# A change to a kernel

A Trainium2 kernel in raw Bass for eight cores. Each change is traced through the code before it is run; then its result is given, and at the end why.

## The inputs

From the reference program:

~~~python
D_MODEL = 1024
BATCH = 8
SEQ = 2048
DEPTH = 4
GRID_W = 64
CTX_LEN = 256
HEAD_DIM = 64
MIX_HALF = D_MODEL // 2
N_Q_HEADS = MIX_HALF // HEAD_DIM
KV_GROUP = 4
N_KV_HEADS = N_Q_HEADS // KV_GROUP
WINDOW = 128
ATTN_BLOCK = 128
AX_DIM = HEAD_DIM // 2
ROPE_BASE = 10000.0
POOL_WIDTH = MIX_HALF
POOL_WINDOWS = (2, 4, 8, 16)
N_POOL_GROUPS = len(POOL_WINDOWS)
POOL_GROUP = POOL_WIDTH // N_POOL_GROUPS
CONV_WIDTH = 31
MLP_HIDDEN = 4 * D_MODEL
Q_WIDTH = N_Q_HEADS * HEAD_DIM
KV_WIDTH = N_KV_HEADS * HEAD_DIM
IN_WIDTH = POOL_WIDTH + Q_WIDTH + 2 * KV_WIDTH
N_EVEN = (DEPTH + 1) // 2
N_ODD = DEPTH // 2
NORM_EPS = 1e-6
NEG_LOGIT = -1e30
kernel_name = 'hybrid_pool_swa_conformer_dit'
def setup_inputs(seed: int = 0) -> dict:
    key = jax.random.key(seed)
    ks = jax.random.split(key, 24)
    f32 = jnp.float32
    D = D_MODEL
    def nrm(k, shape, s):
        return jax.random.normal(k, shape, f32) * s
    return {
        'x': nrm(ks[0], (BATCH, SEQ, D), 1.0),
        'c': nrm(ks[1], (BATCH, D), 1.0),
        'ctx': nrm(ks[2], (BATCH, CTX_LEN, D), 1.0),
        'c_ctx': nrm(ks[3], (D,), 1.0),
        'w_mod': nrm(ks[4], (DEPTH, D, 6 * D), 0.5 * D ** -0.5),
        'b_mod': nrm(ks[5], (DEPTH, 6 * D), 0.02),
        'norm1_g': 1.0 + nrm(ks[6], (DEPTH, D), 0.02),
        'norm2_g': 1.0 + nrm(ks[7], (DEPTH, D), 0.02),
        'mix_w_in': nrm(ks[8], (N_EVEN, D, IN_WIDTH), D ** -0.5),
        'pool_w': nrm(ks[9], (N_EVEN, N_POOL_GROUPS, POOL_GROUP, POOL_GROUP), POOL_GROUP ** -0.5),
        'pool_scale': 1.0 + nrm(ks[10], (N_EVEN, POOL_WIDTH), 0.02),
        'attn_sink': nrm(ks[11], (N_EVEN, N_Q_HEADS), 0.5),
        'mix_w_out': nrm(ks[12], (N_EVEN, POOL_WIDTH + Q_WIDTH, D), (POOL_WIDTH + Q_WIDTH) ** -0.5),
        'conv_w_pw1': nrm(ks[13], (N_ODD, D, 2 * D), D ** -0.5),
        'conv_w_dw': nrm(ks[14], (N_ODD, CONV_WIDTH, D), CONV_WIDTH ** -0.5),
        'conv_b_dw': nrm(ks[15], (N_ODD, D), 0.02),
        'conv_ln_g': 1.0 + nrm(ks[16], (N_ODD, D), 0.02),
        'conv_ln_b': nrm(ks[17], (N_ODD, D), 0.02),
        'conv_w_pw2': nrm(ks[18], (N_ODD, D, D), D ** -0.5),
        'mlp_w1': nrm(ks[19], (DEPTH, D, MLP_HIDDEN), D ** -0.5),
        'mlp_w2': nrm(ks[20], (DEPTH, MLP_HIDDEN, D), MLP_HIDDEN ** -0.5),
        'final_g': 1.0 + nrm(ks[21], (D,), 0.02),
    }
~~~

## The kernel

This version passes the check below. Parts that the changes do not touch are left out, as marked.

~~~python
import numpy as np
from contextlib import ExitStack
import concourse.bass as bass
import concourse.mybir as mybir
from concourse.bass_utils import run_bass_kernel_spmd
F32 = mybir.dt.float32
BF16 = mybir.dt.bfloat16
ALU = mybir.AluOpType
AF = mybir.ActivationFunctionType
D = 1024
S = 2048
L = 256
NT = S + L
DEPTH = 4
EVB = -300
# ... lines 16 to 19 left out
CONVW = 31
HALF = 15
GL = 32
GC = GL + S + 64
GW = GC + L + 32
# ... lines 25 to 32 left out
class Sched:
# ... lines 34 to 38 left out
            self.E[n] = Eng(n, stack.enter_context(nc.semaphore("s_" + n)))
# ... lines 40 to 47 left out
    def _deps(self, eng, reads, writes):
        deps = {}
        def add(e, c):
# ... lines 51 to 80 left out
            eng.q.append(("wait", e.sem, c))
# ... lines 82 to 192 left out
        self.parts = parts
        self.size = size
        self.view = view
        self.slot = None
# ... lines 197 to 202 left out
    def k(self, i=0):
        return (self, i)
    def keys(self):
        return [(self, i) for i in range(self.parts)]
# ... lines 207 to 282 left out
class Rec:
# ... lines 284 to 291 left out
    def add(self, eng, emit, reads, writes, cost, dma=None, table=None, bias=0, soft=(), hold=(), pieces=1):
# ... lines 293 to 298 left out
        o.cost = cost
        o.dma = dma
        o.pieces = pieces
# ... lines 302 to 321 left out
        for s_ in soft:
# ... lines 323 to 388 left out
    def schedule(self):
# ... lines 390 to 474 left out
        while done < len(ops) or ev:
# ... lines 476 to 531 left out
            for o in batch:
                if o is None:
                    continue
                if type(o) is list:
                    for vb in o[0].bufs:
                        vb.left -= 1
                        if vb.left == 0:
                            for j in range(vb.size):
                                vb.pool.free[vb.slot + j] = True
# ... lines 541 to 546 left out
                if type(o) is tuple and len(o) == 3:
                    dqs[0 if o[0].eng == "sp" else 1].append(o)
# ... lines 549 to 558 left out
                for s_ in o.succ:
                    s_.npred -= 1
                    lat = LATPE if (o.eng != "pe" and s_.eng == "pe") else 0.0
                    s_.ready = max(s_.ready, now + lat)
                    if s_.npred == 0:
                        seq += 1
                        if s_.ready <= now + 1e-9:
                            for vb in s_.bufs:
                                vb.hot = True
                            heap_push(ready[s_.eng], (s_.prio, s_.i))
# ... lines 569 to 576 stand in the diff
    return GL + t0 if t0 < S else GC + t0 - S
def build(info=None):
    due = None
    best = None
    for _ in range(PASSES):
        got = {}
        _build(got, due, True)
        if best is None or got["total"] < best[0]:
            best = (got["total"], due)
        due = got["due"]
    return _build(info, best[1], False)
def _build(info, due, dry):
    nc = bass.Bass("TRN2", target_bir_lowering=False, dynamic_dma_scratch_size=4096)
    dt_in = {}
    def din(name, shape):
        dt_in[name] = nc.dram_tensor(name, list(shape), F32, kind="ExternalInput").ap()
        return dt_in[name]
    xp = din("xp", [128, 8 * NT])
    vecd = din("vecp", [128, sum(n for _, n in VEC_LAYOUT)])
    w_mod = din("w_mod", [DEPTH * 12, 128, 4096])
    w_kv = din("w_kv", [2, 128, 2048])
    w_q = din("w_q", [2, 128, 4096])
    w_u = din("w_u", [2, 128, 4096])
# ... lines 600 to 614 stand in the diff
        X = [SB("X%d" % t, [128, 8, TN[t]], F32) for t in range(5)]
        H = [SB("H%d" % t, [128, 8, TN[t]], BF16) for t in range(5)]
        WR = [SB("wr%d" % i, [128, 4096], BF16) for i in range(NSLOT)]
        nvec = sum(n for _, n in VEC_LAYOUT)
        VEC = SB("VEC", [128, nvec], F32)
        MODV2 = [SB("MODV%d" % i, [128, 96], F32) for i in range(2)]
        AB2 = [SB("AB%d" % i, [128, 64], F32) for i in range(2)]
        SC = SB("SC", [128, 16], BF16)
# ... lines 623 to 633 stand in the diff
        CMEAN = CONSTB[:, 544:672]
        CSQ = CONSTB[:, 672:800]
        voff = {}
        o_ = 0
        for nm, n in VEC_LAYOUT:
            voff[nm] = o_
            o_ += n
        def vec(nm, a, b):
            return VEC[:, voff[nm] + a: voff[nm] + b]
# ... lines 643 to 649 left out
        class Layout:
            def __init__(self, top=False):
                self.lo = 0
                self.hi = ARENA_W - GLOBAL_W
                self.top = top
                self.mine = []
            def pool(self, name, count, words, reserve=1, strict=False):
                slots = []
                for _ in range(count):
                    if self.top:
                        self.hi -= words
                        slots.append((self.hi, self.hi + words))
                    else:
                        slots.append((self.lo, self.lo + words))
                        self.lo += words
                assert self.lo <= self.hi, ("arena", name, self.lo, self.hi)
                p = Pool(name, slots, min(reserve, count - 1), strict)
                for i, (a, b) in enumerate(slots):
                    for (q, j, c, d) in arena_live:
                        if c < b and a < d and q not in self.mine:
                            p.blockers[i].append((q, j))
                for i, (a, b) in enumerate(slots):
                    arena_live.append((p, i, a, b))
                self.mine.append(p)
                R.pools.append(p)
                return p
        GLOBAL_W = 0
        NF, NB = 6, 3
# ... lines 678 to 680 left out
        f_p = gl.pool("f", NF, 512, 1)
# ... lines 682 to 687 left out
        def buf(pool, name, view, parts=1):
            return VBuf(pool, name, parts, 1, view)
# ... lines 690 to 741 left out
        def c_dve(n, kind="tt"):
            if kind == "stt":
                return (n + 124) / 960.0
            if kind == "2x":
                return (n / 2 + 66) / 960.0
            return (n + 66) / 960.0
        def ACT(func, f, reads, writes, n, ptr=0, soft=(), bias=0):
            tab = {"Exp": "exp", "Ln": "exp", "Sigmoid": "sig", "Silu": "silu", "Tanh": "silu"}.get(func)
            fn = {"Exp": AF.Exp, "Ln": AF.Ln, "Silu": AF.Silu, "Tanh": AF.Tanh, "Copy": AF.Copy, "Sigmoid": AF.Sigmoid,
                  "Identity": AF.Identity, "Square": AF.Square, "Relu": AF.Relu}[func]
            def emit(Sd):
                out, in_, kw = f()
                Sd.op("act", "activation", (out, in_, fn), kw, phys(reads), phys(writes))
            return R.add("act", emit, reads, writes, c_act(n, ptr), table=tab, soft=soft, bias=bias)
        def DVE(meth, f, reads, writes, cost, eng="dve", bias=0, hold=()):
            def emit(Sd):
                Sd.op(eng, meth, f(), None, phys(reads), phys(writes))
            return R.add(eng, emit, reads, writes, cost, bias=bias, hold=hold)
        def PE(f, reads, writes, cost, bias=0, hold=(), dst=()):
            def emit(Sd):
                lst = f()
                n_ = len(lst)
                for i_, (out, lhsT, rhs, st_, sp_, rd, wr) in enumerate(lst):
                    Sd.mm(out, lhsT, rhs, st_, sp_, phys(rd), phys(wr), i_ == n_ - 1)
            return R.add("pe", emit, reads, writes, cost, bias=bias, hold=hold, soft=R.after(dst))
        def DMA(q, chan, f, reads, writes, nbytes, cost=None, soft=(), bias=0, pieces=1):
            def emit(Sd):
                ch = chan() if callable(chan) else chan
                Sd.dmas(q, Sd.chan(ch), f(), phys(reads), phys(writes))
            return R.add(q, emit, reads, writes, cost if cost is not None else (0.55 if q == "pool" else 0.4), dma=nbytes, soft=soft, bias=bias, pieces=pieces)
        MMC = 0.2157
        def slab(src, cols=4096):
            vb = VBuf(wpool, "w", 1, 1, "w")
            step = cols // WSPLIT
            DMA("pool", lambda: "w%d" % vb.slot, lambda: [(vb.ap[:, i * step:(i + 1) * step], src[:, i * step:(i + 1) * step]) for i in range(WSPLIT)],
                [], vb.keys(), 128 * cols * 4, cost=0.52 * WSPLIT, pieces=WSPLIT)
            return vb
        def hk(t):
            return [k for c in range(8) for k in hc_(t, c)]
        def hc_(t, c):
            return [("H", t, c)] if c < 4 else [("H", t, c, b) for b in range(TN[t] // 128)]
        def hq(t, nl):
            return [("H", t, c, nl) for c in range(4, 8)]
# ... lines 785 to 791 stand in the diff
        ACT("Silu", lambda: (SC[:, :], vec("cvec", 0, 16), {}), VK, [("sc",)], 16)
        def load_x(t, after=()):
            DMA("sp", "x%d" % t, lambda: [(X[t][:, :, :], xp[:, 8 * T0[t]:8 * (T0[t] + TN[t])].rearrange("p (c n) -> p c n", c=8))],
                list(after), [("X", t, c) for c in range(8)], 128 * 8 * TN[t] * 4)
        def mod_slab(l, j, bias=0):
            lb = l % 2
            w = slab(w_mod[l * 12 + j])
            pb = ps("pmod")
            def f():
                lst = []
                wv = w.ap.rearrange("p (k n) -> p k n", k=8)
                for jj in range(4):
                    for k in range(8):
                        lst.append((pb.ap[:, jj * 2:jj * 2 + 2], wv[:, k, jj * 128:(jj + 1) * 128], SC[:, k * 2:k * 2 + 2], k == 0, k == 7,
                                    w.keys() + [("sc",)], pb.keys()))
                return lst
            PE(f, w.keys() + [("sc",)], pb.keys(), 32 * 0.025)
            mv = MODV2[lb][:, :].rearrange("p (j s) -> p j s", s=2)
            bm = vec("bmod", l * 48, (l + 1) * 48)
            DVE("tensor_tensor", lambda: (mv[:, 4 * j:4 * j + 4, :], pb.ap[:, 0:8].rearrange("p (j s) -> p j s", s=2),
                                          bm[:, 4 * j:4 * j + 4].unsqueeze(2).broadcast_to([128, 4, 2]), ALU.add),
                pb.keys() + VK, [("modv", lb, j)], 0.2)
            nrm = {3: 0, 9: 1}.get(j)
            if nrm is not None:
                g = vec("n1g" if nrm == 0 else "n2g", l * 8, (l + 1) * 8)
# ... lines 817 to 821 left out
                sh = mv[:, (3 * nrm) * 8:(3 * nrm + 1) * 8, :]
                for s_ in range(2):
                    DVE("scalar_tensor_tensor", lambda s_=s_: (ab[:, nrm, 0, :, s_], scv[:, :, s_], 1.0, g, ALU.add, ALU.mult),
# ... lines 825 to 829 left out
        def gate(l, which, c, s_):
            q = ((3 * which + 2) * 8 + c) * 2 + s_
            return MODV2[l % 2][:, q:q + 1]
# ... lines 833 to 836 left out
        def rstd_chain(pa, n, comb, func_out):
            pass
        def norm(t, l, nrm):
            n = TN[t]
            s_ = 1 if t == 4 else 0
            for c2 in range(4):
                ACT("Square", lambda c2=c2: (H[t][:, 2 * c2:2 * c2 + 2, :], X[t][:, 2 * c2:2 * c2 + 2, :], {}),
                    [("X", t, 2 * c2), ("X", t, 2 * c2 + 1)], hc_(t, 2 * c2) + hc_(t, 2 * c2 + 1), 2 * n)
            pa = ps("pst", parts=4, zone=1)
            def f():
                return [(pa.ap[32 * (c % 4):32 * (c % 4) + 32, 0:n], ONES[:, :], H[t][:, c, :], c < 4, c >= 4,
                         hc_(t, c) + [("ones",)], [pa.k(c % 4)]) for c in range(8)]
            PE(f, hk(t) + [("ones",)], pa.keys(), 0.55 * n / 512)
            hi = buf(b_p, "hi", "bf")
            s2 = buf(b_p, "s2", "bf")
            ACT("Copy", lambda: (hi.ap[:, 0:n], pa.ap[:, 0:n], {}), pa.keys(), hi.keys(), n, bias=EVB)
            DVE("scalar_tensor_tensor", lambda: (s2.ap[:, 0:n], hi.ap[:, 0:n], vec("negm", 0, 1), pa.ap[:, 0:n], ALU.mult, ALU.add),
                hi.keys() + pa.keys() + VK, s2.keys(), c_dve(n, "stt"), bias=EVB)
            pb = ps("prs")
            PE(lambda: [(pb.ap[:, 0:n], COMB, s2.ap[:, 0:n], True, True, s2.keys() + CK, pb.keys())], s2.keys() + CK, pb.keys(), MMC * n / 512)
            rst = buf(f_p, "rst", "f")
            ACT("Ln", lambda: (rst.ap[:, 0:n], pb.ap[:, 0:n], {"bias": EPST[:, 0:1], "scale": 1.0}), pb.keys() + [("eps",)], rst.keys(), n, 1)
            ACT("Exp", lambda: (rst.ap[:, 0:n], rst.ap[:, 0:n], {"scale": -0.5}), rst.keys(), rst.keys(), n)
            for c in range(8):
                tm = buf(f_p, "tmp", "f")
                if l is None:
                    DVE("scalar_tensor_tensor", lambda c=c, tm=tm: (tm.ap[:, 0:n], X[t][:, c, :], vec("fing", c, c + 1), rst.ap[:, 0:n], ALU.mult, ALU.mult),
                        [("X", t, c)] + rst.keys() + VK, tm.keys(), c_dve(n, "stt"))
                    DMA("sp", lambda tm=tm: "o%d" % tm.slot, lambda c=c, tm=tm: [(outp[:, 8 * T0[t] + c * n:8 * T0[t] + (c + 1) * n], tm.ap[:, 0:n])],
                        tm.keys(), [("out", t, c)], 128 * n * 4)
                else:
                    DVE("scalar_tensor_tensor", lambda c=c, tm=tm: (tm.ap[:, 0:n], X[t][:, c, :], abv(l, nrm, 0, c, s_), rst.ap[:, 0:n], ALU.mult, ALU.mult),
# ... lines 869 to 875 stand in the diff
                pb = ps("po")
                sl = slabs_[oc // 4]
                def f(oc=oc, pb=pb, sl=sl):
                    wv = sl.ap.rearrange("p (k n) -> p k n", k=8)
# ... lines 880 to 886 stand in the diff
            hid_p = lay.pool("hid", 3, 1024)
            last_l = l == DEPTH - 1
            for e_ in range(8):
                wa = slab(w1[l * 8 + e_])
                wb = slab(w2[l * 8 + e_])
                hids = {}
                def stage1(t):
                    n = TN[t]
                    hb = buf(hid_p, "hid", "bf", parts=4)
                    hids[t] = hb
                    for hc in range(4):
                        pb = ps("ph")
                        def f(hc=hc, pb=pb, wa=wa):
                            wv = wa.ap.rearrange("p (k n) -> p k n", k=8)
                            return [(pb.ap[:, 0:n], wv[:, k, hc * 128:(hc + 1) * 128], H[t][:, k, :], k == 0, k == 7,
                                     wa.keys() + hc_(t, k), pb.keys()) for k in range(8)]
                        r = buf(f_p, "rb", "f")
                        PE(f, wa.keys() + hk(t), pb.keys(), 8 * MMC * n / 512, hold=[hb, r])
                        ACT("Relu", lambda pb=pb, r=r: (r.ap[:, 0:n], pb.ap[:, 0:n], {}), pb.keys(), r.keys(), n, bias=EVB)
                        DVE("tensor_tensor", lambda hc=hc, r=r: (hb.ap[:, hc * 512:hc * 512 + n], r.ap[:, 0:n], r.ap[:, 0:n], ALU.mult),
                            r.keys(), [hb.k(hc)], c_dve(n), bias=EVB)
                def stage2(t):
                    n = TN[t]
                    s_ = 1 if t == 4 else 0
                    hb = hids[t]
                    for oc in range(8):
                        pb = ps("pm")
                        def f(oc=oc, pb=pb, wb=wb):
                            wv = wb.ap.rearrange("p (k n) -> p k n", k=4)
                            return [(pb.ap[:, 0:n], wv[:, kk, oc * 128:(oc + 1) * 128], hb.ap[:, kk * 512:kk * 512 + n], kk == 0, kk == 3,
                                     wb.keys() + [hb.k(kk)], pb.keys()) for kk in range(4)]
                        PE(f, wb.keys() + hb.keys(), pb.keys(), 4 * MMC * n / 512)
                        DVE("scalar_tensor_tensor", lambda oc=oc, pb=pb: (X[t][:, oc, :], pb.ap[:, 0:n], gate(l, 1, oc, s_), X[t][:, oc, :], ALU.mult, ALU.add),
# ... lines 920 to 936 left out
        def even_mixer(l, upd, pre=None):
            i2 = l // 2
            lay = Layout()
# ... lines 940 to 980 left out
            def proj(t, full):
# ... lines 982 to 997 left out
                for b in range(nb):
                    pv = ps("pv")
# ... lines 1000 to 1005 left out
                    def fu(b=b, pu=pu, pv=pv):
                        wv = kv.ap[:, 0:2048].rearrange("p (k n) -> p k n", k=8)
                        wuv = wu.ap.rearrange("p (k n) -> p k n", k=8)
                        lst = []
# ... lines 1010 to 1015 left out
                    rd = hk(t) + kv.keys() + (wu.keys() if full else [])
# ... lines 1017 to 1089 left out
            def poolmix(t):
# ... lines 1091 to 1094 left out
                for g4 in range(4):
                    pdd = ps("pdd")
                    def f(g4=g4, pdd=pdd):
                        lst = []
# ... lines 1099 to 1133 left out
            if first:
# ... lines 1135 to 1137 left out
                load_x(3, [("X", 1, 0)])
# ... lines 1139 to 1141 left out
            wo = [slab(w_out[i2 * 2]), slab(w_out[i2 * 2 + 1])]
# ... lines 1143 to 1159 left out
            if upd:
                out(4)
            out(0)
            att(2)
            out(1)
            att(3)
            out(2)
            out(3)
# ... lines 1168 to 1188 stand in the diff
                n = TN[t]
                for c in range(8):
                    cc = c % 2
                    sl = P1[c // 2]
                    pa = ps("pa")
                    pg = ps("pg")
                    sg = buf(f_p, "sig", "f")
                    g = buf(c_p, "gst", "bf")
                    for (colo, pb) in ((256 + cc * 128, pg), (cc * 128, pa)):
                        def f(colo=colo, pb=pb, sl=sl):
                            wv = sl.ap.rearrange("p (k n) -> p k n", k=8)
                            return [(pb.ap[:, 0:n], wv[:, k, colo:colo + 128], H[t][:, k, :], k == 0, k == 7,
# ... lines 1201 to 1209 stand in the diff
                gr = buf(grep_p, "grep", "bf")
                if t == 4:
# ... lines 1212 to 1252 stand in the diff
                DVE("scalar_tensor_tensor", lambda: (s2.ap[:, 0:n], hi.ap[:, 0:n], vec("negm", 0, 1), pst.ap[:, 0:n], ALU.mult, ALU.add),
                    hi.keys() + pst.keys() + VK, s2.keys(), c_dve(n, "stt"), bias=EVB)
                pm = ps("pmean")
                pq = ps("psq")
                PE(lambda: [(pm.ap[:, 0:n], CMEAN, s2.ap[:, 0:n], True, True, s2.keys() + CK, pm.keys()),
                            (pq.ap[:, 0:n], CSQ, s2.ap[:, 0:n], True, True, s2.keys() + CK, pq.keys())],
                   s2.keys() + CK, pm.keys() + pq.keys(), 2 * MMC * n / 512)
                m = buf(f_p, "mean", "f")
                v = buf(f_p, "var", "f")
                ACT("Copy", lambda: (m.ap[:, 0:n], pm.ap[:, 0:n], {}), pm.keys(), m.keys(), n, bias=EVB)
                DVE("tensor_tensor", lambda: (v.ap[:, 0:n], m.ap[:, 0:n], m.ap[:, 0:n], ALU.mult), m.keys(), v.keys(), c_dve(n), bias=EVB)
                DVE("scalar_tensor_tensor", lambda: (v.ap[:, 0:n], v.ap[:, 0:n], -1.0, pq.ap[:, 0:n], ALU.mult, ALU.add), v.keys() + pq.keys(), v.keys(), c_dve(n, "stt"), bias=EVB)
                DVE("tensor_scalar_max", lambda: (v.ap[:, 0:n], v.ap[:, 0:n], 0.0), v.keys(), v.keys(), c_dve(n, "2x"), bias=EVB)
                ACT("Ln", lambda: (v.ap[:, 0:n], v.ap[:, 0:n], {"bias": EPST[:, 0:1], "scale": 1.0}), v.keys() + [("eps",)], v.keys(), n, 1)
# ... lines 1267 to 1276 stand in the diff
                yfs = []
                for c in range(8):
# ... lines 1279 to 1285 stand in the diff
                glu(4)
            glu(0)
            for c in range(8):
                build_dg(c)
            if has4:
                dwln(4)
            glu(1)
            dwln(0)
# ... lines 1294 to 1296 left out
            W2 = [slab(pw2[i2 * 2]), slab(pw2[i2 * 2 + 1])]
# ... lines 1298 to 1305 left out
        ORD = [4, 0, 1, 2, 3]
        load_x(4)
        mod_slab(0, 0)
        mod_slab(0, 1)
        load_x(0, [("modv", 0, 1)])
        mod_slab(0, 2)
        mod_slab(0, 3)
        norm(4, 0, 0)
        norm(0, 0, 0)
# ... lines 1315 to 1322 stand in the diff
        for l in range(DEPTH):
            upd = l < 2
            tiles = ORD if upd else ORD[1:]
            if l % 2 == 0:
                even_mixer(l, upd, pre0 if l == 0 else None)
            else:
                conv_mixer(l, tiles)
            if l == 0:
                gpad()
            mlp(l, tiles, None)
# ... lines 1333 to 1345 left out
        for o in order:
            for (vb, s_) in o.allocs:
                vb.slot = s_
                bind(Sd, vb)
            o.emit(Sd)
        for nm, ch in Sd.chans.items():
            if nm[0] == "o":
                Sd.E["sp"].q.append(("wait", ch.sem, ch.count))
        with nc.Block() as block:
            Sd.flush(block)
    return nc
def _chunkT(v):
# ... lines 1358 to 1364 stand in the diff
    for g, w in enumerate((2, 4, 8, 16)):
        lo = np.clip(t - w // 2, 0, Sx)
        hi = np.clip(t + w - w // 2, 0, Sx)
        cntv = (hi - lo).astype(np.float32)
        M = np.zeros((Sx, Sx), np.float32)
        for to in range(Sx):
            M[lo[to]:hi[to], to] = np.float32(1.0) / cntv[to]
            M[to, to] -= 1.0
# ... lines 1373 to 1378 left out
    bands = np.ascontiguousarray(bands.reshape(20, 128, 128).transpose(1, 0, 2).reshape(128, 20 * 128))
    j = np.arange(128)[:, None]
    q = np.arange(128)[None, :]
    m0 = (j >= q).astype(np.float32)
    m1 = (j <= q).astype(np.float32)
    masks = np.concatenate([m0, m1], axis=1)
    inv = (10000.0 ** (-np.arange(0, 32, 2, dtype=np.float32) / np.float32(32))).astype(np.float32)
    tt = np.arange(S)
    row = (tt // 64).astype(np.float32)
    col = (tt % 64).astype(np.float32)
    rc = np.ones((128, NT), np.float32)
    rs = np.zeros((128, NT), np.float32)
    for p in range(128):
# ... lines 1392 to 1395 left out
        rc[p, :S] = np.cos(ang.astype(np.float32))
        sn = np.sin(ang.astype(np.float32))
        rs[p, :S] = -sn if r < 16 else sn
    pidx = np.arange(128)
    dd = pidx % 64
    pp = (pidx // 64) * 64 + (dd // 32) * 32 + np.where(dd % 32 < 16, dd % 32 + 16, dd % 32 - 16)
    perm = np.zeros((128, 128), np.float32)
    perm[pp, pidx] = 1.0
    rs = np.ascontiguousarray(rs[pp, :])
# ... lines 1405 to 1413 stand in the diff
    w = np.asarray(w, np.float32)
    return w.reshape(nk, 128, ncol).transpose(1, 0, 2).reshape(128, nk * ncol)
def _prep_shared(inp):
    f = lambda a: np.ascontiguousarray(np.asarray(a, np.float32))
    sh = {}
    wm = f(inp["w_mod"])
    sh["w_mod"] = np.stack([_rows(wm[l][:, j * 512:(j + 1) * 512], 8, 512) for l in range(DEPTH) for j in range(12)])
    sh["bmod"] = np.concatenate([_chunkT(inp["b_mod"][l]) for l in range(DEPTH)], axis=1)
    sh["n1g"] = np.concatenate([_chunkT(inp["norm1_g"][l]) for l in range(DEPTH)], axis=1)
    sh["n2g"] = np.concatenate([_chunkT(inp["norm2_g"][l]) for l in range(DEPTH)], axis=1)
    d = np.arange(64)
    kcols = np.concatenate([1024 + g * 64 + d for g in range(2)])
    vcols = np.arange(1152, 1280)
    qcols = np.concatenate([np.concatenate([512 + (g * 4 + c) * 64 + d for g in range(2)]) for c in range(4)])
    wi = f(inp["mix_w_in"])
    kvc = np.concatenate([kcols, vcols])
    sh["w_kv"] = np.stack([_rows(wi[i][:, kvc], 8, 256) for i in range(2)])
    sh["w_q"] = np.stack([_rows(wi[i][:, qcols], 8, 512) for i in range(2)])
    sh["w_u"] = np.stack([_rows(wi[i][:, 0:512], 8, 512) for i in range(2)])
    pw = f(inp["pool_w"])
    sh["pool_w"] = np.stack([pw[i].transpose(1, 0, 2).reshape(128, 512) for i in range(2)])
    sh["pscale"] = np.concatenate([_chunkT(inp["pool_scale"][i]) for i in range(2)], axis=1)
    p = np.arange(128)
    sh["sinkc"] = np.concatenate([np.stack([np.asarray(inp["attn_sink"], np.float32)[i][(p // 64) * 4 + c] for c in range(4)], axis=1)
                                  for i in range(2)], axis=1).astype(np.float32)
    arows = np.concatenate([np.concatenate([512 + (g * 4 + c) * 64 + d for g in range(2)]) for c in range(4)])
    rows = np.concatenate([np.arange(512), arows])
    wo = f(inp["mix_w_out"])[:, rows, :]
    sh["w_out"] = np.stack([_rows(wo[i][:, h * 512:(h + 1) * 512], 8, 512) for i in range(2) for h in range(2)])
    pcols = np.concatenate([np.concatenate([np.arange(2 * s_ * 128, 2 * s_ * 128 + 256), np.arange(1024 + 2 * s_ * 128, 1024 + 2 * s_ * 128 + 256)])
                            for s_ in range(4)])
# ... lines 1445 to 1456 stand in the diff
    m2 = f(inp["mlp_w2"])
    sh["w1"] = np.stack([_rows(m1[l][:, e * 512:(e + 1) * 512], 8, 512) for l in range(DEPTH) for e in range(8)])
    sh["w2"] = np.stack([_rows(m2[l][e * 512:(e + 1) * 512, :], 4, 1024) for l in range(DEPTH) for e in range(8)])
    sh["fing"] = _chunkT(inp["final_g"])
    constb, bands, rope, negm = _consts()
    sh["bands"] = bands
    sh["constb"] = constb
    sh["ropet"] = rope
    sh["negm"] = negm
    return {k: np.ascontiguousarray(v, dtype=np.float32) for k, v in sh.items()}
def _pack_vec(sh, cv):
    m = {k: v for k, v in sh.items() if k not in [nm for nm, _ in VEC_LAYOUT]}
    m["vecp"] = np.ascontiguousarray(np.concatenate([cv if nm == "cvec" else sh[nm] for nm, _ in VEC_LAYOUT], axis=1), dtype=np.float32)
    return m
def run(inputs, cores=8):
    x = np.asarray(inputs["x"], np.float32)
    ctx = np.asarray(inputs["ctx"], np.float32)
    c = np.asarray(inputs["c"], np.float32)
    c_ctx = np.asarray(inputs["c_ctx"], np.float32)
    sh = _prep_shared(inputs)
    in_maps = []
    for b in range(cores):
        cv = np.stack([_chunkT(c[b]), _chunkT(c_ctx)], axis=2).reshape(128, 16)
        m = _pack_vec(sh, cv)
        xt = np.concatenate([x[b].T, ctx[b].T], axis=1)
        m["xp"] = np.ascontiguousarray(np.concatenate([_rows(xt[:, T0[t]:T0[t] + TN[t]], 8, TN[t]) for t in range(5)], axis=1))
# ... lines 1483 to 1486 left out
    for r in res.results:
        o = np.asarray(r["outp"]).reshape(128, 4, 8, 512)
        outs.append(np.ascontiguousarray(o.transpose(1, 3, 2, 0).reshape(S, D)))
    return np.stack(outs, axis=0).astype(np.float32)
def kernel(**inputs):
    return run(inputs)
~~~

## The check

Each version is built for the chip and then run in the instruction-level simulator with its race detector on. The run must end, and the outputs must be finite and agree with the reference within bounds. A version can fail by a data race, a semaphore race, a deadlock, NaN or inf, wrong values, a read of memory that it has not written, or a refusal by the build. The simulator fills memory that was never written with NaN and refuses most reads of bytes that still belong to an earlier tile.

## Change 1, to the kernel above

~~~diff
--- before.py
+++ after.py
@@ -569,8 +569,8 @@
                         else:
                             heap_push(ev, (s_.ready, seq, (s_,)))
         return order, now, busy
-VEC_LAYOUT = [("n1g", 32), ("n2g", 32), ("bmod", 192), ("pscale", 8), ("sinkc", 8), ("bdw", 16),
-              ("lng", 16), ("lnb", 16), ("fing", 8), ("cvec", 16), ("negm", 1)]
+VEC_LAYOUT = [("n1g", 32), ("n2g", 32), ("bmod", 192), ("pscale", 8), ("sinkc", 8), ("bdw", 32),
+              ("lng", 32), ("lnb", 32), ("fing", 8), ("cvec", 16), ("negm", 1)]
 TN = [512, 512, 512, 512, 256]
 T0 = [0, 512, 1024, 1536, 2048]
 def gcol(t0):
@@ -600,15 +600,16 @@
     pool_w = din("pool_w", [2, 128, 512])
     w_out = din("w_out", [4, 128, 4096])
     pw1 = din("pw1", [8, 128, 4096])
-    dwT = din("dwT", [128, 512])
+    dwT = din("dwT", [128, 1024])
     pw2 = din("pw2", [4, 128, 4096])
     w1 = din("w1", [DEPTH * 8, 128, 4096])
     w2 = din("w2", [DEPTH * 8, 128, 4096])
-    constd = din("constb", [128, 800])
+    constd = din("constb", [128, 864])
     bandd = din("bands", [128, 2560])
     ropet = din("ropet", [128, 2 * S])
     outp = nc.dram_tensor("outp", [128, 8 * S], F32, kind="ExternalOutput").ap()
-    gscr = nc.dram_tensor("gscr", [D, GW], BF16).ap()
+    gscr = nc.dram_tensor("gscr", [D, 2, GW // 2], BF16).ap()
+    tscr = nc.dram_tensor("tscr", [5, 8, 65536], BF16).ap()
     with ExitStack() as st:
         def SB(name, shape, dt):
             return st.enter_context(nc.sbuf_tensor(name, shape, dt))
@@ -623,11 +624,12 @@
         ONES = SB("ONES", [128, 32], BF16)
         ONE1 = SB("ONE1", [128, 64], BF16)
         EPST = SB("EPST", [128, 1], F32)
-        CONSTB = SB("CONSTB", [128, 800], BF16)
-        ARENA_W = 17200
+        CONSTB = SB("CONSTB", [128, 864], BF16)
+        ARENA_W = 17120
         ART = SB("ARENA", [128, ARENA_W], F32)
         PSB = st.enter_context(nc.psum_tensor("ps", [128, 4096], F32))
-        IDB = CONSTB[:, 0:32]
+        IDB = CONSTB[:, 0:16]
+        EVOD = [CONSTB[:, 800:832], CONSTB[:, 832:864]]
         MSK = CONSTB[:, 32:288].rearrange("p (a b) -> p a b", a=2)
         PRM = CONSTB[:, 288:416]
         COMB = CONSTB[:, 416:544]
@@ -785,7 +787,7 @@
         VK = [("vec",)]
         CK = [("const",)]
         DMA("sp", "const", lambda: [(VEC[:, :], vecd)], [], VK, 128 * nvec * 4)
-        DMA("pool", "constb", lambda: [(CONSTB[:, :], constd)], [], CK, 128 * 800 * 4)
+        DMA("pool", "constb", lambda: [(CONSTB[:, :], constd)], [], CK, 128 * 864 * 4)
         DVE("memset", lambda: (ONES[:, :], 1.0 / 1024.0), [], [("ones",)], 0.1)
         DVE("memset", lambda: (ONE1[:, :], 1.0), [], [("one1",)], 0.1)
         DVE("memset", lambda: (EPST[:, :], EPS), [], [("eps",)], 0.1)
@@ -869,7 +871,7 @@
                         [("X", t, c)] + rst.keys() + abkeys(l, nrm, s_), tm.keys(), c_dve(n, "stt"))
                     ACT("Identity", lambda c=c, tm=tm: (H[t][:, c, :], tm.ap[:, 0:n], {"bias": abv(l, nrm, 1, c, s_), "scale": 1.0}),
                         tm.keys() + abkeys(l, nrm, s_), hc_(t, c), n, 1)
-        def proj_out(slabs_, t, l):
+        def proj_out(slabs_, t, l, split=False):
             n = TN[t]
             s_ = 1 if t == 4 else 0
             for oc in range(8):
@@ -880,7 +882,13 @@
                     return [(pb.ap[:, 0:n], wv[:, k, (oc % 4) * 128:(oc % 4 + 1) * 128], H[t][:, k, :], k == 0, k == 7,
                              sl.keys() + hc_(t, k), pb.keys()) for k in range(8)]
                 PE(f, sl.keys() + hk(t), pb.keys(), 8 * MMC * n / 512)
-                DVE("scalar_tensor_tensor", lambda oc=oc, pb=pb: (X[t][:, oc, :], pb.ap[:, 0:n], gate(l, 0, oc, s_), X[t][:, oc, :], ALU.mult, ALU.add),
+                def fx(oc=oc, pb=pb):
+                    xv, pv = X[t][:, oc, :], pb.ap[:, 0:n]
+                    if split:
+                        xv = xv.rearrange("q (n p) -> q p n", p=2)
+                        pv = pv.rearrange("q (p n) -> q p n", p=2)
+                    return (xv, pv, gate(l, 0, oc, s_), xv, ALU.mult, ALU.add)
+                DVE("scalar_tensor_tensor", fx,
                     pb.keys() + gkeys(l, 0) + [("X", t, oc)], [("X", t, oc)], c_dve(n, "stt"), bias=EVB)
         def mlp(l, tiles, hook):
             lay = Layout(top=True)
@@ -1168,21 +1176,20 @@
         def conv_mixer(l, tiles):
             i2 = l // 2
             lay = Layout()
-            GRW = 540
+            GRW = 268
             NG = 3
             y_p = lay.pool("y", 8, 512, 7, True)
-            dwt_p = lay.pool("dwt", 1, 256)
             c_p = lay.pool("c", 6, 256, 5, True)
-            grep_p = lay.pool("grep", NG, 2 * GRW)
+            grep_p = lay.pool("grep", NG, 4 * GRW)
             dgw_p = lay.pool("dgw", 8, 512)
-            dwt = buf(dwt_p, "dwt", "f")
-            DMA("sp", "dwt", lambda: [(dwt.ap[:, 0:256], dwT[:, i2 * 256:(i2 + 1) * 256])], [], dwt.keys(), 128 * 256 * 4)
+            dwt = buf(f_p, "dwt", "f")
+            DMA("sp", "dwt", lambda: [(dwt.ap[:, 0:512], dwT[:, i2 * 512:(i2 + 1) * 512])], [], dwt.keys(), 128 * 512 * 4)
             dg = [buf(dgw_p, "dgw", "bf") for _ in range(8)]
             def build_dg(c):
                 def f():
                     d4 = dwt.ap.rearrange("p (c x) -> p c x", c=8)
-                    return (dg[c].ap.rearrange("p (x m) -> p x m", m=32), IDB.unsqueeze(1).broadcast_to([128, 32, 32]),
-                            d4[:, c, :].unsqueeze(2).broadcast_to([128, 32, 32]), ALU.mult)
+                    return (dg[c].ap.rearrange("p (x m h) -> p x m h", m=16, h=2), IDB.unsqueeze(1).unsqueeze(3).broadcast_to([128, 32, 16, 2]),
+                            d4[:, c, :].rearrange("p (x h) -> p x h", h=2).unsqueeze(2).broadcast_to([128, 32, 16, 2]), ALU.mult)
                 DVE("tensor_tensor", f, CK + dwt.keys(), dg[c].keys(), 1.15)
             P1 = [slab(pw1[i2 * 4 + i]) for i in range(4)]
             def glu(t):
@@ -1201,9 +1208,10 @@
                                      sl.keys() + hc_(t, k), pb.keys()) for k in range(8)]
                         PE(f, sl.keys() + hk(t), pb.keys(), 8 * MMC * n / 512, hold=[sg, g])
                     ACT("Tanh", lambda sg=sg, pg=pg: (sg.ap[:, 0:n], pg.ap[:, 0:n], {"scale": 0.5}), pg.keys(), sg.keys(), n, bias=EVB)
-                    DVE("scalar_tensor_tensor", lambda sg=sg, pa=pa, g=g: (g.ap[:, 0:n], sg.ap[:, 0:n], 1.0, pa.ap[:, 0:n], ALU.add, ALU.mult),
+                    DVE("scalar_tensor_tensor", lambda sg=sg, pa=pa, g=g: (g.ap[:, 0:n].rearrange("q (p n) -> q n p", p=2), sg.ap[:, 0:n].rearrange("q (n p) -> q n p", p=2), 1.0,
+                                                                              pa.ap[:, 0:n].rearrange("q (n p) -> q n p", p=2), ALU.add, ALU.mult),
                         pa.keys() + sg.keys(), g.keys(), c_dve(n, "stt"), bias=EVB)
-                    DMA("sp", lambda g=g: "g%d" % g.slot, lambda c=c, g=g: [(gscr[c * 128:(c + 1) * 128, gcol(T0[t]):gcol(T0[t]) + n], g.ap[:, 0:n])],
+                    DMA("sp", lambda g=g: "g%d" % g.slot, lambda c=c, g=g: [(gscr[c * 128:(c + 1) * 128, :, gcol(T0[t]) // 2:gcol(T0[t]) // 2 + n // 2], g.ap[:, 0:n].rearrange("q (p n) -> q p n", p=2))],
                         g.keys(), [("Gd", c, t)], 128 * n * 2)
             def chunk(t, c, pst, ys, yfs):
                 n = TN[t]
@@ -1212,41 +1220,48 @@
                     rd = [("Gd", c, 4)]
                 else:
                     rd = [("Gd", c, tj) for tj in range(max(0, t - 1), min(3, t + 1) + 1)]
-                w = n + 28
+                nh = n // 2
+                w = nh + 12
                 q0 = gcol(T0[t]) - HALF
                 def fl():
-                    gv = gr.ap.rearrange("p (j x) -> p j x", j=4)
-                    return [(gv[32 * s4:32 * s4 + 32, :, 0:w],
-                             gscr[c * 128:(c + 1) * 128, q0 + s4:q0 + s4 + w].rearrange("(j m) t -> m j t", j=4)) for s4 in range(4)]
-                DMA("sp", lambda: "gr%d" % gr.slot, fl, rd + [("gpad",)], gr.keys(), 128 * 4 * w * 2, cost=1.85, pieces=4)
+                    gv = gr.ap.rearrange("p (j x) -> p j x", j=8)
+                    lst = []
+                    for h in range(2):
+                        for a in range(4):
+                            q = q0 + 2 * a + h
+                            lst.append((gv[64 * h + 16 * a:64 * h + 16 * a + 16, :, 0:w],
+                                        gscr[c * 128:(c + 1) * 128, q % 2, q // 2:q // 2 + w].rearrange("(j m) t -> m j t", j=8)))
+                    return lst
+                DMA("sp", lambda: "gr%d" % gr.slot, fl, rd + [("gpad",)], gr.keys(), 128 * 8 * w * 2, cost=3.6, pieces=8)
                 py = ps("py", parts=1)
                 def f():
-                    gv = gr.ap.rearrange("p (j x) -> p j x", j=4)
-                    d4 = dg[c].ap.rearrange("p (j r m) -> p j r m", j=4, m=32)
+                    gv = gr.ap.rearrange("p (j x) -> p j x", j=8)
+                    d4 = dg[c].ap.rearrange("p (j r m) -> p j r m", j=8, m=32)
                     lst = []
-                    for r in range(8):
-                        for j in range(4):
-                            lst.append((py.ap[32 * j:32 * j + 32, 0:n], d4[:, j, r, :], gv[:, j, 4 * r:4 * r + n], r == 0, r == 7,
-                                        dg[c].keys() + gr.keys(), py.keys()))
+                    for x in range(2):
+                        for r in range(4):
+                            for j in range(4):
+                                lst.append((py.ap[32 * j:32 * j + 32, x * nh:(x + 1) * nh], d4[:, 4 * x + j, r, :], gv[:, 4 * x + j, 4 * r:4 * r + nh], r == 0, r == 3,
+                                            dg[c].keys() + gr.keys(), py.keys()))
                     return lst
-                y = buf(y_p, "y", "f")
-                PE(f, dg[c].keys() + gr.keys(), py.keys(), 8 * 0.216 * n / 512)
+                y = buf(y_p, "y", "f", parts=2)
+                PE(f, dg[c].keys() + gr.keys(), py.keys(), max(0.87 * n / 512, 0.8))
                 yf = buf(c_p, "ybf", "bf")
                 yq = buf(c_p, "ysq", "bf")
-                bd = vec("bdw", i2 * 8 + c, i2 * 8 + c + 1)
-                ACT("Identity", lambda: (y.ap[:, 0:n], py.ap[:, 0:n], {"bias": bd, "scale": 1.0}), py.keys() + VK, y.keys(), n, 1, bias=EVB)
+                for x in range(2):
+                    bd = vec("bdw", (i2 * 8 + c) * 2 + x, (i2 * 8 + c) * 2 + x + 1)
+                    ACT("Identity", lambda x=x, bd=bd: (y.ap[:, x * nh:(x + 1) * nh], py.ap[:, x * nh:(x + 1) * nh], {"bias": bd, "scale": 1.0}), py.keys() + VK, [y.k(x)], nh, 1, bias=EVB)
                 ACT("Square", lambda: (yq.ap[:, 0:n], y.ap[:, 0:n], {}), y.keys(), yq.keys(), n)
                 DVE("tensor_copy", lambda: (yf.ap[:, 0:n], y.ap[:, 0:n]), y.keys(), yf.keys(), c_dve(n, "2x"))
                 ys.append(y)
                 yfs.append((yf, yq))
-                if c % 2 == 1:
-                    (f0, q0_), (f1, q1_) = yfs[c - 1], yfs[c]
-                    def fst():
-                        return [(pst.ap[32 * i:32 * i + 32, 0:n], ONES[:, :], b_.ap[:, 0:n], c == 1, c == 7,
-                                 [("ones",)] + b_.keys(), [pst.k(i)]) for i, b_ in enumerate((f0, q0_, f1, q1_))]
-                    PE(fst, [("ones",)] + f0.keys() + q0_.keys() + f1.keys() + q1_.keys(), pst.keys(), 0.23 * n / 512)
+                def fst():
+                    return [(pst.ap[32 * i:32 * i + 32, 0:nh], EVOD[i % 2], b_.ap[:, x * nh:(x + 1) * nh], c == 0 and x == 0, c == 7 and x == 1,
+                             CK + b_.keys(), [pst.k(i)]) for x in range(2) for i, b_ in enumerate((yf, yf, yq, yq))]
+                PE(fst, CK + yf.keys() + yq.keys(), pst.keys(), 0.23 * n / 512)
             def ln(t, pst, ys):
-                n = TN[t]
+                nt = TN[t]
+                n = nt // 2
                 hi = buf(b_p, "hi", "bf")
                 s2 = buf(b_p, "s2", "bf")
                 ACT("Copy", lambda: (hi.ap[:, 0:n], pst.ap[:, 0:n], {}), pst.keys(), hi.keys(), n, bias=EVB)
@@ -1267,10 +1282,21 @@
                 ACT("Exp", lambda: (v.ap[:, 0:n], v.ap[:, 0:n], {"scale": -0.5}), v.keys(), v.keys(), n)
                 for c in range(8):
                     y = ys[c]
-                    DVE("tensor_tensor", lambda y=y: (y.ap[:, 0:n], y.ap[:, 0:n], m.ap[:, 0:n], ALU.subtract), y.keys() + m.keys(), y.keys(), c_dve(n))
-                    DVE("tensor_tensor", lambda y=y: (y.ap[:, 0:n], y.ap[:, 0:n], v.ap[:, 0:n], ALU.mult), y.keys() + v.keys(), y.keys(), c_dve(n))
-                    ACT("Silu", lambda y=y, c=c: (H[t][:, c, :], y.ap[:, 0:n], {"bias": vec("lnb", i2 * 8 + c, i2 * 8 + c + 1), "scale": vec("lng", i2 * 8 + c, i2 * 8 + c + 1)}),
-                        y.keys() + VK, hc_(t, c), n, 2)
+                    T = buf(c_p, "T", "bf", parts=2)
+                    def bc(z):
+                        return z.ap[:, 0:n].unsqueeze(1).broadcast_to([128, 2, n])
+                    def yv(y):
+                        return y.ap[:, 0:nt].rearrange("q (x n) -> q x n", x=2)
+                    DVE("tensor_tensor", lambda y=y: (yv(y), yv(y), bc(m), ALU.subtract), y.keys() + m.keys(), y.keys(), c_dve(nt))
+                    DVE("tensor_tensor", lambda y=y: (yv(y), yv(y), bc(v), ALU.mult), y.keys() + v.keys(), y.keys(), c_dve(nt))
+                    for x in range(2):
+                        q = (i2 * 8 + c) * 2 + x
+                        ACT("Silu", lambda y=y, x=x, q=q, T=T: (T.ap[:, x * n:(x + 1) * n], y.ap[:, x * n:(x + 1) * n], {"bias": vec("lnb", q, q + 1), "scale": vec("lng", q, q + 1)}),
+                            [y.k(x)] + VK, [T.k(x)], n, 1)
+                    DMA("sp", lambda T=T: "t%d" % T.slot, lambda T=T, c=c: [(tscr[t, c, 0:128 * nt].rearrange("(x q n) -> q x n", x=2, q=128), T.ap[:, 0:nt].rearrange("q (x n) -> q x n", x=2))],
+                        T.keys(), [("Td", t, c)], 128 * nt * 2)
+                    DMA("sp", "h%d" % (c % 4), lambda c=c: [(H[t][:, c, :], tscr[t, c, 0:128 * nt].rearrange("(q n) -> q n", q=128))],
+                        [("Td", t, c)], hc_(t, c), 128 * nt * 2)
             def dwln(t):
                 pst = ps("pstat", parts=4, zone=1)
                 ys = []
@@ -1279,7 +1305,7 @@
                     chunk(t, c, pst, ys, yfs)
                 ln(t, pst, ys)
             def out(t):
-                proj_out(W2, t, l)
+                proj_out(W2, t, l, True)
                 norm(t, l, 1)
             has4 = 4 in tiles
             if has4:
@@ -1315,8 +1341,8 @@
         def gpad():
             zb = buf(f_p, "zero", "bf")
             DVE("memset", lambda: (zb.ap[:, 0:512], 0.0), [], zb.keys(), 0.5)
-            DMA("sp", "gpad", lambda: [(gscr[:, a:b].rearrange("(c p) t -> p c t", p=128), zb.ap[:, 0:512].rearrange("p (c t) -> p c t", c=8)[:, :, 0:b - a])
-                                       for (a, b) in ((0, GL), (GL + S, GC), (GC + L, GW))], zb.keys() + [("X", 3, 7)], [("gpad",)], 3000000, cost=15.0)
+            DMA("sp", "gpad", lambda: [(gscr[:, h, a // 2:b // 2].rearrange("(c p) t -> p c t", p=128), zb.ap[:, 0:512].rearrange("p (c t) -> p c t", c=8)[:, :, 0:(b - a) // 2])
+                                       for (a, b) in ((0, GL), (GL + S, GC), (GC + L, GW)) for h in range(2)], zb.keys() + [("X", 3, 7)], [("gpad",)], 3000000, cost=15.0)
         def pre0():
             mod_slab(0, 4)
             mod_slab(0, 5)
@@ -1358,7 +1384,8 @@
     v = np.asarray(v, np.float32).reshape(-1, 128)
     return np.ascontiguousarray(v.T)
 def _consts():
-    ident = np.tile(np.eye(32, dtype=np.float32), (4, 1)) * np.float32(0.5)
+    ident = np.concatenate([np.tile(np.eye(16, dtype=np.float32), (8, 1)) * np.float32(0.5), np.zeros((128, 16), np.float32)], axis=1)
+    par = np.arange(128)[None, :] % 2
     bands = np.zeros((4, 5, 128, 128), np.float32)
     Sx = 384
     t = np.arange(Sx)
@@ -1405,9 +1432,10 @@
     rope = np.concatenate([np.concatenate([rc[:, T0[t_]:T0[t_] + TN[t_]], rs[:, T0[t_]:T0[t_] + TN[t_]]], axis=1) for t_ in range(4)], axis=1)
     quad = (np.arange(128) // 32)
     comb = np.full((128, 128), 1.0 / 16, np.float32)
-    cmean = np.where((quad % 2 == 0)[:, None], np.float32(1.0 / 16), np.float32(0)) * np.ones((1, 128), np.float32)
-    csq = np.where((quad % 2 == 1)[:, None], np.float32(1.0 / 16), np.float32(0)) * np.ones((1, 128), np.float32)
-    constb = np.concatenate([ident, masks, perm, comb, cmean, csq], axis=1).astype(np.float32)
+    cmean = np.where(quad[:, None] == par, np.float32(1.0 / 16), np.float32(0))
+    csq = np.where(quad[:, None] == 2 + par, np.float32(1.0 / 16), np.float32(0))
+    evod = np.concatenate([np.where(np.arange(128)[:, None] % 2 == q_, np.float32(1.0 / 1024), np.float32(0)) * np.ones((1, 32), np.float32) for q_ in range(2)], axis=1)
+    constb = np.concatenate([ident, masks, perm, comb, cmean, csq, evod], axis=1).astype(np.float32)
     negm = np.where(np.arange(128) % 32 < 16, 0.0, -1.0).astype(np.float32)[:, None]
     return constb, bands, rope, negm
 def _rows(w, nk, ncol):
@@ -1445,12 +1473,22 @@
     p1 = f(inp["conv_w_pw1"])[:, :, pcols]
     sh["pw1"] = np.stack([_rows(p1[i][:, h * 512:(h + 1) * 512], 8, 512) for i in range(2) for h in range(4)])
     dw = np.asarray(inp["conv_w_dw"], np.float32)
-    dw4 = np.zeros((2, 32, D), np.float32)
-    dw4[:, :CONVW] = dw
-    sh["dwT"] = np.concatenate([dw4[i].reshape(8, 4, 8, 4, 32).transpose(1, 4, 2, 3, 0).reshape(128, 256) for i in range(2)], axis=1)
-    sh["bdw"] = np.concatenate([_chunkT(inp["conv_b_dw"][i]) for i in range(2)], axis=1)
-    sh["lng"] = np.concatenate([_chunkT(inp["conv_ln_g"][i]) for i in range(2)], axis=1)
-    sh["lnb"] = np.concatenate([_chunkT(inp["conv_ln_b"][i]) for i in range(2)], axis=1)
+    pt = np.arange(128)
+    sft = 2 * ((pt % 64) // 16) + pt // 64
+    dwt = np.zeros((2, 128, 8, 8, 4, 2), np.float32)
+    for q_ in range(128):
+        for r in range(4):
+            for ph in range(2):
+                tap = 8 * r + sft[q_] - ph
+                if 0 <= tap < CONVW:
+                    dwt[:, q_, :, :, r, ph] = dw[:, tap, :].reshape(2, 8, 8, 16)[:, :, :, q_ % 16]
+    sh["dwT"] = np.concatenate([dwt[i].reshape(128, 512) for i in range(2)], axis=1)
+    def _half(v):
+        v = np.asarray(v, np.float32).reshape(8, 2, 64)
+        return np.ascontiguousarray(np.repeat(v, 2, axis=2).reshape(16, 128).T)
+    sh["bdw"] = np.concatenate([_half(inp["conv_b_dw"][i]) for i in range(2)], axis=1)
+    sh["lng"] = np.concatenate([_half(inp["conv_ln_g"][i]) for i in range(2)], axis=1)
+    sh["lnb"] = np.concatenate([_half(inp["conv_ln_b"][i]) for i in range(2)], axis=1)
     p2 = f(inp["conv_w_pw2"])
     sh["pw2"] = np.stack([_rows(p2[i][:, h * 512:(h + 1) * 512], 8, 512) for i in range(2) for h in range(2)])
     m1 = f(inp["mlp_w1"])
~~~

### Trace

Step 1. The diff, in order.
- VEC_LAYOUT: bdw, lng, lnb 16 to 32 columns.
- dwT 1024 wide, constb 864, gscr [D, 2, 1216], new DRAM tscr [5, 8, 65536].
- CONSTB 864, ARENA_W 17120, IDB 16 columns, new EVOD; constb DMA size.
- proj_out: `split`, permuted views of X and PSUM.
- conv pools: GRW 268, grep 4*GRW, dwt moved to f_p, build_dg in four dims.
- glu: parity-split g and a two-plane store.
- chunk: 8 load pieces, 32 matmuls of nh columns, y with 2 parts, per-half bias, statistics matmuls.
- ln: half width, T buffers, channels "t%d" and "h%d", keys ("Td", t, c).
- gpad by plane; host constants.

Step 2. SBUF bytes per partition. CONSTB adds 64*2 = 128. VEC adds 48*4 = 192. The arena drops 80*4 = 320. The net is 0. The conv layout was 4096+256+1536+3240+4096 = 13224 words and is 4096+1536+3216+4096 = 12944 now, 280 less against an arena only 80 smaller. A grep slot of 1072 words holds 2144 bf16 = 8*268. A c slot of 256 words holds T's 512 bf16. An f slot of 512 words holds dwt. Space closes.

Step 3. Constants. Columns: 32+256+128*4+64 = 864. `IDB = CONSTB[:, 0:16]` is the identity on p%16, times 0.5, which pays for tanh+1. EVOD sits at 800 and 832, where evod is appended. MSK to CSQ keep their offsets because ident stays 32 wide.

Step 4. glu. With n=512, g[p*256+i] takes time 2i+p, from sg and pa viewed "(n p)". gcol is even for every tile (32, 544, 1056, 1568, 2144), so plane p, index gcol//2+i is time 2i+p. Reads and writes stay in the tiles named by g, sg and pa. The single PSUM input of the DVE instruction is legal; its output is SBUF, so narrow-write rules for PSUM do not apply.

Step 5. Does the load stay inside written DRAM? For t=0, q0=17, first index 8. For t=3, q0=1553, q=1560, 780+268 = 1048. For t=4, q0=2129, q=2136, 1068+140 = 1208, below 1216. gpad writes planes at 0:16, 1040:1072, 1200:1216, both h, so every gap is zeroed. A middle tile t=1 reaches 15 columns back and 14 forward, covered by `rd` over t-1 to t+1. "gpad" is in the reads too. No unwritten byte is found.

Step 6. Taps. Partition 64h+16a+m holds channel 16j+m at time q0+2a+h+2u. Column i, row r reads u=4r+i, time q0+2i+s+8r with s=2a+h, exactly `sft`. The host takes tap = 8r+s-ph, so the output is time 2i+ph. For ph=0 the taps 0..30 are used and 31 dropped; for ph=1, -1 is dropped and 30 is reached at r=3, s=7. The last column is 12+nh = w. Weight column 2m+h of block (j, r): `"p (x m h)"` against dwt's (j, r, h) order. Output partition is 32j+2m+ph, half x holding group 4x+j. Right.

Step 7. Can the second half's start matmul damage the first? x=1, r=0 clears the bits of the whole bank in quadrant j. By the Trainium skill's PSUM page only bits are cleared, not data, and the x=0 group ended at its r=3 before. Matmuls land in issue order, by the same page. The x=0 columns survive.

Step 8. Legality of build_dg: out [128, 32, 16, 2], inputs with zero steps in dims 1 and 3, or in dim 2. That is three free dims beside the partition. The tensor-tensor layout has three 3-D patterns and the partition count is carried separately, so it fits.

Step 9. Statistics. Quadrants 0..3 take (yf, even), (yf, odd), (yq, even), (yq, odd). Each starts at c=0, x=0 and stops at c=7, x=1, accumulating both halves on columns 0:nh; 16 matmuls per quadrant, with no second start between. cmean picks quad == q%2, csq quad == 2+q%2; 16 hi rows and 16 lo rows over 16 give the mean. Partition parity of y is its time parity, so m and v broadcast over x match. The later half-width `pm`, `pq`, `m`, `v` use n = nt//2.

Step 10. Bias and layer-norm vectors. `_half` gives row q, column 2c+x = v[c, x, q//2]. Channel of py row q in half x is 64x+q//2. They match; index (i2*8+c)*2+x ends at 31 of 32.

Step 11. DRAM round trip. Write address x*128*256+q*256+i. Read row Q = address//512 = 64x+q//2, column (q%2)*256+i. So H gets true channels, parity-split time. For t=4, 128*256 elements, same formula with 128. The matmul keeps column order, and proj_out's `"q (n p) -> q p n"` on X against `"q (p n) -> q p n"` on PSUM restores time. Both in-place X views are identical.

Step 12. Ordering. Two DMAs of one queue are not ordered when the later reads what the earlier writes; the load of H lists ("Td", t, c) as read and the store as write, the same form as Gd between glu and chunk. H's earlier matmul readers are covered by hc_(t, c) in writes. Layer 3's stores meet layer 1's loads through the same Td keys. T reuse passes through T.keys().

Step 13. Channels. "t%d" follows a slot, so its earlier transfer ends before reuse. `"h%d" % (c % 4)` is shared by c=0 and c=4. The c=4 load waits for Td(4), not for the c=0 load. Could a matmul waiting for h0's first count be met by c=4's increments? The skill's DMA page warns of two in-flight DMAs on one semaphore. Whether `Sd.dmas` waits for a channel's earlier count before issuing lies in left-out lines. The printed lines neither show the race nor exclude it; it stays open.

Step 14. Slots. dwt holds one of six f slots until the eight build_dg; norm needs two (rst, tmp), ln two (mean, var), mlp one. Five remain. T joins the strict c pool, and each T waits only on ops recorded before it; its release needs its own store. The y pool has 8 slots of 8 chunks as before. No cycle appears, although the allocator's body is left out.

Step 15. Late binding: `x`, `bd`, `q`, `T`, `y`, `c` are bound by defaults or are per-call locals; `fst` uses its call's yf, yq. Ten new semaphores are few against the 256 on the core, of which some are reserved.

Step 16. Weighing. Index algebra, bounds, space and dependencies close. The riskiest new access is the load of H from tscr; its ("Td", t, c) key closes the data order. The h channel sharing is the remaining doubt and would be a semaphore race. The forecast is a pass.

Verdict before the run: it passes the check (chance of passing: 73 in 100).

### Result

The version failed with a semaphore race.

~~~text
SemaphoreRace: PE (I-16888) waits for semaphore $137 c_h0 >= 272, which can be met by SP (I-25723) (incremented it to 272) and also by SP (I-25726) (incremented it to 288): on hardware the wait may pass after either.
~~~

## Trying a fix

Step 13 left this open. PE (I-16888) waits for c_h0 >= 272, the seventeenth load; SP's I-25723 raises it to 272 and unordered I-25726, the eighteenth, to 288. Sharing by `c % 4` caused it. Because separate tiles' loads are unordered too, each (t, c) needs its own channel.

~~~diff
--- before.py
+++ after.py
@@ -1296,5 +1296,5 @@
                     DMA("sp", lambda T=T: "t%d" % T.slot, lambda T=T, c=c: [(tscr[t, c, 0:128 * nt].rearrange("(x q n) -> q x n", x=2, q=128), T.ap[:, 0:nt].rearrange("q (x n) -> q x n", x=2))],
                         T.keys(), [("Td", t, c)], 128 * nt * 2)
-                    DMA("sp", "h%d" % (c % 4), lambda c=c: [(H[t][:, c, :], tscr[t, c, 0:128 * nt].rearrange("(q n) -> q n", q=128))],
+                    DMA("sp", "h%d_%d" % (t, c), lambda c=c: [(H[t][:, c, :], tscr[t, c, 0:128 * nt].rearrange("(q n) -> q n", q=128))],
                         [("Td", t, c)], hc_(t, c), 128 * nt * 2)
             def dwln(t):
~~~

Each channel now serves one H chunk. Its layer 3 load must follow the layer 1 readers of that chunk, so their wait for 16 precedes the increment to 32. The count grows from 4 channels to 40, likely within the 256 on the core, of which some are reserved, given that c_h0 has number 137. Slots and data order are unchanged. A second fault hidden by the race, in values or in the single `dwt` channel, is the remaining risk. Chance of passing: 84 in 100.

The patched version passed the check.

The run confirms that separate channels clear the race on `c_h0`, with nothing left for the check to find; the patched version was not run on a chip. It cures the fault and gives up no overlap, only more semaphores. "Each (t, c) needs its own channel" is too strong: a dependency that ordered each load after the previous one on its channel would also do. That separate tiles' loads are unordered, and that 40 channels fit, rested on left-out lines.

## Why change 1 failed

The rule comes from the message: a wait for a count must be met by one set of increments only. A later increment is safe when it is ordered after the wait or after the increments that the wait counted. The message reports an increment ordered after neither. It does not name the two chunks, but the c=4 load of a tile shows the gap: its keys `("Td", t, 4)` and `hc_(t, 4)` touch nothing of the c=0 load. Before the change ACT's Silu wrote `H[t][:, c, :]` itself, so no such load existed.

A chip is exposed too: the Trainium skill's DMA page says that with two transfers in flight on one semaphore, the later one's engine increments can fill the count while the earlier data is still missing. PE could then read stale H.

The trace in hindsight. Step 13 found the spot: "The c=4 load waits for Td(4), not for the c=0 load". It then left the matter open on `Sd.dmas`, and Step 16 forecast a pass over it, resting on the data key `("Td", t, c)`. That key orders a store before its load; it says nothing about two loads that count on one semaphore.

The printed code gave the sign. Apart from `"dwt"`, which each conv layer uses once, the reused channels printed elsewhere follow the buffer: `"w%d" % vb.slot`, `"g%d" % g.slot`, `"gr%d" % gr.slot`, `"o%d" % tm.slot`. Reusing such a slot supplies the order, as Step 13 itself said of `"t%d"`. `c % 4` follows no buffer, since each chunk of H has its own bytes. Setting the 2 loads per tile on each channel against the DMA page's warning would have made a semaphore race the forecast.

Step 5 has a small slip: the last time read is q0+7+2(nh+11), which is 15 columns past the tile, not 14. The neighbour tile in `rd` covers it either way.

To carry over. When a change adds DMAs that share a channel, for example one named by a loop index taken modulo a number, list the transfers on each channel. Apart from transfers that every wait counts together, find the dependency that orders each later one after the earlier one's completion, or after the waits for the earlier one's count. A key that orders the data of each transfer does not order two transfers to different bytes on one semaphore.
